# A change to a kernel

A Trainium2 kernel in raw Bass. Each change is traced through the code before it is run; then its result is given, and at the end why.

## The inputs

From the reference program:

~~~python
D_MODEL = 1024
BATCH = 1
SEQ = 256
DEPTH = 2
CTX_LEN = 256
GRID_W = 64
N_MIXERS = 4
ALPHA = (2 * DEPTH) ** 0.25
BETA = (8 * DEPTH) ** -0.25
LN_EPS = 1e-5
ATT_HEADS = 8
ATT_HEAD_DIM = D_MODEL // (2 * ATT_HEADS)
ROPE_THETA = 10000.0
Q_BLOCK = 128
POOL_WINDOWS = (2, 4, 8, 16)
POOL_GROUP = D_MODEL // len(POOL_WINDOWS)
FFT_GROUPS = 4
FFT_GROUP = D_MODEL // FFT_GROUPS
HY_BANDS = 16
HY_EMB = 2 * HY_BANDS + 1
HY_FILTER_HIDDEN = 64
HY_TARGET = 1e-2
HY_FAST = 0.3
HY_SLOW = 1.5
N_EXPERTS = 16
N_GROUPS = 4
EXPERTS_PER_GROUP = N_EXPERTS // N_GROUPS
TOP_K = 2
D_EXPERT = 1024
MOE_BLOCK = 256
kernel_name = "hybrid_diffusion_interleaved_moe_trunk"
_drawn_inputs = setup_inputs
def setup_inputs(seed: int = 0) -> dict:
    key = jax.random.key(seed)
    ks = list(jax.random.split(key, 40))
    f32 = jnp.float32
    def nrm(i, shape, s):
        return jax.random.normal(ks[i], shape, f32) * s
    nA, nB, nC, nD = n_layers_of(0), n_layers_of(1), n_layers_of(2), n_layers_of(3)
    D = D_MODEL
    return {
        "x": nrm(0, (BATCH, SEQ, D), 1.0),
        "c": nrm(1, (BATCH, D), 1.0),
        "ctx": nrm(2, (BATCH, CTX_LEN, D), 1.0),
        "c_ctx": nrm(3, (D,), 1.0),
        "mod_w": nrm(4, (DEPTH, D, 6 * D), 0.3 * D ** -0.5),
        "mod_b": nrm(5, (DEPTH, 6 * D), 0.02),
        "ln_g": 1.0 + nrm(6, (DEPTH, 2, D), 0.02),
        "ln_b": nrm(7, (DEPTH, 2, D), 0.02),
        "attn_wqkv": nrm(8, (nA, D, 3 * D), D ** -0.5),
        "attn_wo": nrm(9, (nA, D, D), BETA * D ** -0.5),
        "attn_lam": nrm(10, (nA, 4, ATT_HEAD_DIM), 0.1),
        "attn_subln": 1.0 + nrm(11, (nA, 2 * ATT_HEAD_DIM), 0.02),
        "pool_w": nrm(12, (nB, len(POOL_WINDOWS), POOL_GROUP, POOL_GROUP), BETA * POOL_GROUP ** -0.5),
        "pool_scale": 1.0 + nrm(13, (nB, D), 0.02),
        "fnet_w": nrm(14, (nC, D, D), BETA * D ** -0.5),
        "fnet_b": nrm(15, (nC, D), 0.02),
        "hy_win": nrm(16, (nD, D, 3 * D), D ** -0.5),
        "hy_bin": nrm(17, (nD, 3 * D), 0.02),
        "hy_conv_w": nrm(18, (nD, 3, 3 * D), 3 ** -0.5),
        "hy_conv_b": nrm(19, (nD, 3 * D), 0.02),
        "hy_f1": nrm(20, (nD, HY_EMB, HY_FILTER_HIDDEN), HY_EMB ** -0.5),
        "hy_fb1": nrm(21, (nD, HY_FILTER_HIDDEN), 0.02),
        "hy_f2": nrm(22, (nD, HY_FILTER_HIDDEN, HY_FILTER_HIDDEN), HY_FILTER_HIDDEN ** -0.5),
        "hy_fb2": nrm(23, (nD, HY_FILTER_HIDDEN), 0.02),
        "hy_f3": nrm(24, (nD, HY_FILTER_HIDDEN, 2 * D), 0.02),
        "hy_freq": 1.0 + nrm(25, (nD, HY_FILTER_HIDDEN), 0.02),
        "hy_skip": nrm(26, (nD, D), 0.1),
        "hy_wo": nrm(27, (nD, D, D), BETA * D ** -0.5),
        "hy_bo": nrm(28, (nD, D), 0.02),
        "router_w": nrm(29, (D, N_EXPERTS), D ** -0.5),
        "router_b": nrm(30, (N_EXPERTS,), 0.01),
        "moe_wg": nrm(31, (DEPTH, N_EXPERTS, D, D_EXPERT), D ** -0.5),
        "moe_wu": nrm(32, (DEPTH, N_EXPERTS, D, D_EXPERT), D ** -0.5),
        "moe_wd": nrm(33, (DEPTH, N_EXPERTS, D_EXPERT, D), BETA * D_EXPERT ** -0.5),
    }
def setup_inputs(seed=0):
    import zlib
    import numpy as np
    out = dict(_drawn_inputs(seed))
    spreads = {}
    factors = {}
    for name, (base, spread) in spreads.items():
        noise = np.random.default_rng([zlib.crc32(name.encode()), seed]).standard_normal(out[name].shape)
        drawn = base * np.exp(spread * noise) if base else spread * noise
        out[name] = __import__('jax').numpy.asarray(drawn.astype(out[name].dtype))
    for name, factor in factors.items():
        out[name] = (out[name] * factor).astype(out[name].dtype)
    return out
~~~

## The kernel

This version passes the check below. Parts that the changes do not touch are left out, as marked.

~~~python
import math
from contextlib import ExitStack
import concourse.bass as bass
from concourse import mybir
F32 = mybir.dt.float32
I32 = mybir.dt.int32
ALU = mybir.AluOpType
ACT = mybir.ActivationFunctionType
AX = mybir.AxisListType.X
P = 128
D = 1024
KT = D // P
TOK = 256
TT = TOK // P
NB = 512
HALF = D // 2
HEADS, HD = 8, 64
HPJ = 4
KEYS = 2 * TOK
KEYT = KEYS // P
NE, NG, EG = 16, 4, 4
SLOTS = 64
DEPTH = 2
ALPHA = (2 * DEPTH) ** 0.25
EPS = 1e-5
LAM_INIT = 0.8 - 0.6 * math.exp(-0.3 * 0)
SCALE = HD ** -0.5
NMOD = 6 * D // NB
SH1, SC1, G1, SH2, SC2, G2 = range(6)
RING = 10
SHIFT = 2
UNIT = 4096
EU = 6
BAND = P + 8
PHASE_A = ([("mod", m) for m in range(4)]
           + [(k, j) for j in range(2) for k in ("q", "k", "v")] + [("wo", 0), ("wo", 1)])
A_POS = {u: n for n, u in enumerate(PHASE_A)}
NA = len(PHASE_A)
SUMS = [(0, m) for m in range(4, NMOD)] + [(1, m) for m in range(NMOD)]
SUMS0 = NMOD - 4
NSUM = len(SUMS)
BC = [(0, m) for m in range(6)]
POOL_UNIT = NE * EU
LAYER_BASE = [0, POOL_UNIT + 1]
PAIRS = NE // 2
GROUPS = [(kind, j, t) for j in range(2) for kind, n in (("q", 2), ("k", 4), ("v", 4)) for t in range(n)]
EVAC, _n = [], {"dve": 0, "act": 0}
for _kind, _j, _t in GROUPS:
    _e = "dve" if _kind == "q" or (_kind == "k" and _t < TT) else "act"
    EVAC.append((_e, _n[_e]))
    _n[_e] += 1
QK = [g for g, (kind, _, _) in enumerate(GROUPS) if kind != "v"]
QK_N = {g: n for n, g in enumerate(QK)}
STEPS = [(j, t, h) for j in range(2) for t in range(TT) for h in range(HPJ)]
NS = len(STEPS)
FILL = {s: [] for s in range(NS + 3)}
# ... lines 57 to 60 left out
JOBS = ("lncols", "g1_0", "cols", "g1_1", "gt_0", "joint_0", "joint_1", "gt_1", "rbias")
JOB_AT = {10: (0,), 11: (1,), 12: (2, 3), 13: (4,), 14: (5,), 15: (6,), 16: (7, 8)}
JOB_BANK = (6, 6, 7, 6, 6, 7, 6, 2, 3)
C_ID, C_TRI, C_ONE, C_IOTA, C_SELL, C_SELC = (P * i for i in range(6))
C_ROW = 6 * P
C_PLUS = C_ROW + 2 * NMOD - 1
C_LT = C_PLUS + 1
C_SUM = C_LT + EG * EG
C_EPS = C_SUM + NE
C_FLAT = C_EPS + 1
C_END = C_FLAT + 1
def constants():
# ... lines 73 to 96 left out
    rope = np.ascontiguousarray(rope.reshape(TT, P, 2 * HD).transpose(1, 0, 2).reshape(P, -1))
    band = np.zeros((TOK, 4, TOK), np.float32)
    for g, win in enumerate((2, 4, 8, 16)):
        for s in range(TOK):
            lo, hi = max(s - win // 2, 0), min(s - win // 2 + win, TOK)
            band[lo:hi, g, s] = 1.0 / (hi - lo)
            band[s, g, s] -= 1.0
    c[:, C_FLAT] = np.round(band.sum(0, dtype=np.float64), 6)[0, 0]
    near = np.stack([band[0:P, :, 0:BAND], band[P:TOK, :, TOK - BAND:TOK]], 1)
    return {"consts": c, "rope": rope, "band": np.ascontiguousarray(near.reshape(P, -1))}
def trunk(nc, x, c, ctx, c_ctx, mod_w, mod_b, ln_g, ln_b, attn_wqkv, attn_wo, attn_lam, attn_subln,
          pool_w, pool_scale, router_w, router_b, moe_wg, moe_wu, moe_wd, consts, rope, band, out):
    with ExitStack() as st:
        def sb(name, n, dt=F32, p=P):
            return st.enter_context(nc.sbuf_tensor(name, [p, n], dt))
        sems = {}
        def sem(name):
            if name not in sems:
                sems[name] = st.enter_context(nc.semaphore(name))
            return sems[name]
        ring = sb("ring", RING * UNIT)
        xn = sb("xn", TT * D)
        tra = sb("tra", 2 * D)
# ... lines 120 to 132 left out
        ps = st.enter_context(nc.psum_tensor("ps", [P, 8, NB], F32))
# ... lines 134 to 145 left out
        def one(a, k, s=0):
            return a[:, s, k % 4, k // 4:k // 4 + 1]
        def xone(b, n, k):
            return xcol[:, b, n, k % 4, k // 4:k // 4 + 1]
        def slot(s):
            return ring[:, s * UNIT:(s + 1) * UNIT]
        hT = ring[:, 4 * UNIT:5 * UNIT].rearrange("p (k t) -> p k t", k=KT)
        kT = ring[:, 5 * UNIT:6 * UNIT].rearrange("p (h t) -> p h t", h=HEADS)
        vv = ring[:, 6 * UNIT:7 * UNIT].rearrange("p (t n) -> p t n", t=KEYT)
        hnat = ring[:, 6 * UNIT:7 * UNIT].rearrange("p (t n) -> p t n", t=KEYT)
        e8, e9 = 8 * UNIT, 9 * UNIT
        qT = [a.rearrange("p (h t) -> p h t", h=HPJ) for a in (ring[:, 7 * UNIT:7 * UNIT + 1024], ring[:, e9:e9 + D])]
        osb = ring[:, 7 * UNIT + 2048:8 * UNIT].rearrange("p (t n) -> p t n", t=TT)
        cin = ring[:, 7 * UNIT + 2048:8 * UNIT].rearrange("p (t n) -> p t n", t=TT)
        modc = ring[:, e8:e8 + 2 * D]
        mod = ring[:, e8 + 2 * D:e8 + 4 * D]
        nat = [ring[:, e8 + i * NB:e8 + i * NB + NB] for i in range(2)]
        rtmp = [ring[:, e8 + i * NB:e8 + i * NB + NB] for i in (2, 3)]
        gate1 = ring[:, e9 + D:e9 + 2 * D]
        small9 = ring[:, e9 + 2 * D:e9 + 3 * D]
        ybuf = ring[:, e9 + 3 * D:e9 + 4 * D]
        zbuf = [ring[:, e9:e9 + D], small9]
        pr = [work[:, b * 2 * NB:(b + 1) * 2 * NB].rearrange("p (n k) -> p n k", n=2) for b in range(2)]
        att = [tra[:, b * NB:(b + 1) * NB] for b in range(2)]
        aT = [tra[:, (2 + b) * NB:(3 + b) * NB] for b in range(2)]
        oT = [a.rearrange("p (k t) -> p k t", k=KT) for a in (ring[:, e8:e8 + D], tra[:, 0:D])]
        ropes = small9[:, 0:256].rearrange("p (t c n) -> p t c n", t=TT, c=2)
        lamb = small9[:, 256:512]
# ... lines 174 to 199 left out
        pair_b = pair[:, TT * NG * EG * EG:]
        prob = small[:, 0:32].rearrange("p (t e) -> p t e", t=TT)
        sel = small[:, 32:64].rearrange("p (t e) -> p t e", t=TT)
        wgt = small[:, 64:96].rearrange("p (t e) -> p t e", t=TT)
        rt = small[:, 128:160].rearrange("p (t e) -> p t e", t=TT)
        gs = small[:, 160:168].rearrange("p (t g) -> p t g", t=TT)
        gt2 = small[:, 168:176].rearrange("p (t g) -> p t g", t=TT)
        col = small[:, 176:186]
        def ring_slot(v):
            return (v + SHIFT) % RING, v // RING + 1
        def landed(eng, v):
            s, n = ring_slot(v)
            eng.wait_ge(sem(f"ring_loaded_{s}"), 16 * n)
        def used(eng, v):
            eng.wait_ge(sem("unit_used"), NA + v + 1)
        def early_used(eng, unit):
            eng.wait_ge(sem("unit_used"), A_POS[unit] + 1)
        def score_bank(s):
            return 0 if s in (10, 12, 14) else 2
        def group_done(eng, g):
            kind, j, t = GROUPS[g]
            if t == (1 if kind == "q" else 3):
                early_used(eng, (kind, j))
            else:
                eng.wait_ge(sem("qkv_done"), sum(1 for k2, _, t2 in GROUPS[:g + 1] if t2 != (1 if k2 == "q" else 3)))
        def mixed(eng, t, h):
            if t == 0:
                eng.wait_ge(sem("mix_done"), 2)
            else:
                early_used(eng, ("wo", h))
# ... lines 230 to 232 left out
            else:
                if h is None:
                    eng.wait_ge(sem("norm_act"), 3 * n + 3)
                eng.wait_ge(sem("norm_dve"), n + 1)
        def in_order(n, to, src):
            if n == 1:
                return to, src
            return to.rearrange("p (k f) -> p f k", k=4), src.rearrange("p (f k) -> p f k", k=4)
        def first_unit(layer, e):
            return LAYER_BASE[layer] + e * EU
        def further(eng, layer, chunk, body, first=None, end=None):
            eng.wait_ge(sem("routed"), layer + 1)
            chunks = eng.value_load(nchunk[0:1, 0:1], min_val=0, max_val=TOK // SLOTS - 1)
            with eng.If(chunks > 0):
                if first is not None:
                    first()
                with eng.Fori(0, chunks) as ci:
                    if chunk is not None:
                        chunk(ci)
                    with eng.Fori(0, NE) as e:
                        body(ci * NE + e, e)
                if end is not None:
                    end()
        def columns(w, n):
            return w[:, n * NB:(n + 1) * NB].rearrange("(k p) n -> p k n", p=P)
        def early_slot(u):
            return (u, 1) if u < 4 else (u % 2, 1 + (u - 2) // 2)
        block = st.enter_context(nc.Block())
        @block.sync
        def _(sp):
            def load(dst, src, s):
                sp.dma_start(dst, src).then_inc(s, 16)
            load(crow[0:KT], c.rearrange("a (k p) -> (a k) p", p=P), sem("c_loaded"))
            load(crow[KT:2 * KT], c_ctx.rearrange("(k p) -> k p", p=P), sem("c_loaded"))
            load(cst[:, :], consts, sem("consts_loaded"))
            for u, (kind, i) in enumerate(PHASE_A):
                if u >= 4:
                    sp.wait_ge(sem("unit_used"), u - 3 if u < 6 else u - 1)
                w, n = {"mod": (mod_w[0], i), "q": (attn_wqkv[0], i), "k": (attn_wqkv[0], 2 + i),
                        "v": (attn_wqkv[0], 4 + i), "wo": (attn_wo[0], i)}[kind]
                s, _ = early_slot(u)
                load(slot(s).rearrange("p (k n) -> p k n", k=KT), columns(w, n), sem(f"early_loaded_{s}"))
                if u == 0:
                    load(rows[0][0:NMOD, :], mod_b[0].rearrange("(m n) -> m n", n=NB), sem("rows_loaded_0"))
                if u == 3:
                    load(xn[:, :].rearrange("p (t n) -> p t n", t=TT), x[0].rearrange("(t p) n -> p t n", p=P),
                         sem("x_loaded"))
                    load(cin, ctx[0].rearrange("(t p) n -> p t n", p=P), sem("ctx_loaded"))
            def slot_free(v):
                if v < 2:
                    sp.wait_ge(sem("summed"), NSUM - 1 + v)
                elif v < 6:
                    sp.wait_ge(sem("oT_done"), 2 * TT)
                elif v == 6:
                    sp.wait_ge(sem("mix_done"), 2)
                elif v == 7:
                    normed(sp, 0, 1)
                elif v < RING:
                    sp.wait_ge(sem("unit_used"), NA - RING + v + 1)
                else:
                    used(sp, v - RING)
            def load_expert(layer, e):
                for n in range(EU):
                    v = first_unit(layer, e) + n
                    slot_free(v)
                    s, _ = ring_slot(v)
                    src = (moe_wg, moe_wu, moe_wd)[n // 2][layer, e, (n % 2) * HALF:(n % 2 + 1) * HALF, :]
                    load(slot(s).rearrange("p (k n) -> p k n", k=4), src.rearrange("(p k) n -> p k n", p=P),
                         sem(f"ring_loaded_{s}"))
            def further_loads(layer):
                def body(n, e):
                    used(sp, first_unit(layer, NE) - 1)
                    sp.wait_ge(sem(f"x{layer}_down"), n + 1)
                    for u in range(EU):
                        w = (moe_wg, moe_wu, moe_wd)[u // 2][layer]
                        src = w[bass.ds(e, 1), (u % 2) * HALF:(u % 2 + 1) * HALF, :].rearrange("e (p k) n -> p (e k) n", p=P)
                        load(slot(u).rearrange("p (k n) -> p k n", k=4), src, sem(f"x{layer}_loaded"))
                further(sp, layer, None, body, end=lambda: sp.wait_ge(sem("further_done"), layer + 1))
            for layer in range(DEPTH):
                for e in range(NE):
                    load_expert(layer, e)
                further_loads(layer)
                if layer == 0:
                    slot_free(POOL_UNIT)
                    s, _ = ring_slot(POOL_UNIT)
                    load(slot(s)[:, 0:2048].rearrange("p (k n) -> p k n", k=KT),
                         pool_w[0].rearrange("g (k p) n -> p (g k) n", p=P), sem("pool_loaded"))
                    load(slot(s)[:, 2048:2048 + TT * 4 * BAND], band, sem(f"ring_loaded_{s}"))
            for t in range(TT):
                for h in range(2):
                    sp.wait_ge(sem("out_ready"), 2 * t + h + 1)
                    load(out[0, t * P:(t + 1) * P, h * NB:(h + 1) * NB], xn[:, t * D + h * NB:t * D + (h + 1) * NB],
                         sem("stored"))
            sp.wait_ge(sem("stored"), 16 * 2 * TT)
        @block.gpsimd
        def _(pool):
            for n, (layer, m) in enumerate(SUMS):
                s = 2 + n % 2
                if n < 2:
                    pool.wait_ge(sem("unit_used"), s + 1)
                else:
                    pool.wait_ge(sem("summed"), n - 1)
                pool.dma_start(slot(s).rearrange("p (k n) -> p k n", k=KT), columns(mod_w[layer], m))\
                    .then_inc(sem(f"sum_loaded_{n % 2}"), 16)
            pool.wait_ge(sem("job_out"), 7)
            pool.wait_ge(sem("pool_loaded"), 16)
            pw = slot(ring_slot(POOL_UNIT)[0])[:, 0:2048].rearrange("p (g k n) -> p g k n", g=4, k=2)
            for g in range(4):
                gate = joint[:, g * TOK:(g + 1) * TOK].unsqueeze(1).to_broadcast([P, 2, TOK])
                nc.gpsimd.tensor_tensor(pw[:, g], pw[:, g], gate, ALU.mult).then_inc(sem("pool_gated"), 1)
        @block.tensor
        def _(pe):
            mm = nc.tensor.matmul
            def bank(b, p0=0, p1=P, n0=0, n1=NB):
                return ps[p0:p1, b, n0:n1]
            def turn_blocks(b, src, n=4):
                for k in range(n):
                    last = nc.tensor.transpose(bank(b, 0, P, k * P, k * P + P), src[:, k * P:k * P + P], ident)
                return last
            def early(unit):
                s, n = early_slot(A_POS[unit])
                pe.wait_ge(sem(f"early_loaded_{s}"), 16 * n)
                return slot(s).rearrange("p (k n) -> p k n", k=KT)
            def pick(row, m=P):
                return cst[0:NMOD, C_ID + row:C_ID + row + 1].to_broadcast([NMOD, m])
# ... lines 358 to 363 left out
            for m in range(4 + 1):
                if m < 4:
# ... lines 366 to 368 left out
                    for r in range(2):
                        for g in range(4):
                            k = 4 * r + g
                            last = mm(bank(3 * (m % 2), 32 * g, 32 * g + 32), cs[:, 32 * k:32 * k + 32], w[:, k, :],
                                      start=(r == 0), stop=(r == 1), skip_group_check=True)
                    last.then_inc(sem("unit_used"), 1)
                if m:
                    n = m - 1
# ... lines 377 to 395 left out
            for i in range(KEYT):
                pe.wait_ge(sem("hnat_ready"), i + 1)
                for b in range(2):
                    part = 2 * i + b
                    if part >= 4:
                        pe.wait_ge(sem("hT_copied"), part - 3)
                    turn_blocks(4 + part % 4, hnat[:, i, b * NB:(b + 1) * NB]).then_inc(sem("hT_done"), 1)
            pe.wait_ge(sem("hT_copied"), 2 * KEYT)
            def out_of_psum(g):
                e, n = EVAC[g]
                pe.wait_ge(sem(f"qkv_out_{e}"), n + 1)
            def group(g):
# ... lines 408 to 411 left out
                for k in range(KT):
                    last = mm(bank(g % 2), hT[:, k, t * P:t * P + P], w[:, k, :], start=(k == 0), stop=(k == KT - 1))
                last.then_inc(sem("unit_used" if t == (1 if kind == "q" else 3) else "qkv_done"), 1)
            def turn(g):
                if g in QK_N:
# ... lines 417 to 440 left out
            def turn_probs(s):
                pe.wait_ge(sem("att_ready"), s + 1)
                if s:
                    pe.wait_ge(sem("aT_copied"), s)
                turn_blocks(4, att[s % 2]).then_inc(sem("aT_done"), 1)
# ... lines 446 to 457 left out
            def turn_heads(t):
                pe.wait_ge(sem("o_normed"), t + 1)
                if t == 0:
                    pe.wait_ge(sem("job_out"), 7)
                for b in range(2):
                    turn_blocks((6, 4)[t] + b, osb[:, t, b * NB:(b + 1) * NB]).then_inc(sem("oT_done"), 1)
            def project(t, h):
                wo = early(("wo", h))
                pe.wait_ge(sem("oT_copied"), 2 * (t + 1))
                for k in range(KT):
                    last = mm(bank(2 * t + h), oT[t][:, k, :], wo[:, k, :], start=(k == 0), stop=(k == KT - 1))
                last.then_inc(sem("unit_used" if t else "mix_done"), 1)
            def columns_of(bk, sources):
                c0 = 0
# ... lines 472 to 540 left out
            NT_BANK = (4, 6, 5, 7)
            def keep_clock(bk, n):
                for _ in range(n):
                    mm(bank(bk), ident, cst[:, 0:NB], start=True, stop=True, skip_group_check=True)
            def open_sums(t, k, start):
                to = bank(2 * t + k // 4)
                to = to.rearrange("p (f k) -> p k f", k=4) if start else to.rearrange("p (k f) -> p k f", k=4)
                return mm(to[:, k % 4, :], xT8[:, k, t * P:t * P + P], ident, start=start and k % 4 == 0, stop=True,
                          skip_group_check=True)
            def route(layer):
                n = 2 * layer
                for part in range(2 * TT):
                    t, b = part // 2, part % 2
                    normed(pe, n, t, b)
                    turn_blocks(NT_BANK[part], xn[:, t * D + b * NB:t * D + (b + 1) * NB]).then_inc(sem("nT_done"), 1)
                    if part == 1:
                        keep_clock(NT_BANK[2], 3)
                keep_clock(0, 1)
# ... lines 559 to 573 left out
                    pe.wait_ge(sem("xT8_act"), (KT + 4) * layer + k + 1)
# ... lines 575 to 577 left out
                tri, every = cst[:, C_TRI:C_TRI + P], cst[:, C_ONE:C_ONE + P]
                for lhs, t, c, first, end in ((tri, 0, 0, 1, 1), (every, 0, 1, 1, 0), (tri, 1, 1, 0, 1),
                                              (every, 0, 2, 1, 0), (every, 1, 2, 0, 1)):
                    last = mm(bank(6, 0, P, NE * c, NE * c + NE), lhs, sel[:, t, :], start=bool(first), stop=bool(end),
                              skip_group_check=True)
                last.then_inc(sem("rank_done"), 1)
            def gather(bk, b, slots=P):
                for k in range(4):
                    for t in range(TT):
                        c0 = t * D + b * NB + k * P
                        last = mm(bank(bk, 0, P, k * P, k * P + slots), xn[:, c0:c0 + P], sgat[:, t, 0:slots],
                                  start=(t == 0), stop=(t == TT - 1), skip_group_check=True)
                return last
            def two_halves(b, lhs, w, k0):
                for k in range(4):
                    for h in range(2):
                        last = mm(ps[SLOTS * h:SLOTS * h + SLOTS, b, :], lhs(k0 + k), w[:, k, h * NB:(h + 1) * NB],
                                  start=(k0 + k == 0), stop=(k0 + k == KT - 1), skip_group_check=True)
                return last
            def scatter(sw):
                for t in range(TT):
                    for h in range(2):
                        last = mm(bank(2 * t + h), sw[SLOTS * h:SLOTS * h + SLOTS, t * P:t * P + P],
                                  ysb[SLOTS * h:SLOTS * h + SLOTS, :], start=False, stop=True, skip_group_check=True)
                return last
            def turn_hidden():
                every = hmid.rearrange("p (f k) -> p k f", k=4)
                for k in range(4):
                    last = nc.tensor.transpose(bank(7, 0, P, k * P, k * P + P), every[:, k, :], ident)
                return last
            def turn_weights():
                for t in range(TT):
                    last = nc.tensor.transpose(bank(4, 0, P, t * P, t * P + P), ssc[:, t, :], ident)
                return last
            def slots_in(pb, e2):
                return lambda k: xg[pb][:, k, SLOTS * e2:SLOTS * e2 + SLOTS]
            def h_tile(k):
                return hTt[:, k % 4, SLOTS * (k // 4):SLOTS * (k // 4) + SLOTS]
            def ring_unit(v):
                landed(pe, v)
                return slot(ring_slot(v)[0]).rearrange("p (k n) -> p k n", k=4)
            def last_row(bk, row):
                return mm(bank(bk), cst[32:48, C_ID + 32 + row:C_ID + 33 + row].to_broadcast([16, P]), lnrows,
                          start=True, stop=True)
            def expert(layer, e):
                q, v, pr_, e2 = NE * layer + e, first_unit(layer, e), e // 2, e % 2
                gq = 2 * PAIRS * layer
                x_in = slots_in(pr_ % 2, e2)
                pe.wait_ge(sem("xg_copied"), 4 * (gq + 2 * pr_ + 1))
                pe.wait_ge(sem("swT_copied"), q + 1)
                for b in range(2):
                    for n in range(2):
                        if e2 == 0 and (b, n) == (0, 1):
                            pe.wait_ge(sem("xg_copied"), 4 * (gq + 2 * pr_ + 2))
                        two_halves(4 + b, x_in, ring_unit(v + 2 * b + n), 4 * n).then_inc(sem("unit_used"), 1)
                if pr_ + 1 < PAIRS:
                    pe.wait_ge(sem("sgat_ready"), PAIRS * layer + pr_ + 2)
                    gather(6, e2).then_inc(sem("gather_done"), 1)
                elif layer == DEPTH - 1:
                    last_row(6, 6 + e2).then_inc(sem("lng_spread"), 1)
                pe.wait_ge(sem("h_ready"), q + 1)
                turn_hidden().then_inc(sem("hT_turned"), 1)
                if e + 1 < NE:
                    pe.wait_ge(sem("ssc_ready"), q + 2)
                    turn_weights().then_inc(sem("sw_turned"), 1)
                pe.wait_ge(sem("hTt_copied"), q + 1)
                if pr_ + 1 < PAIRS:
                    pe.wait_ge(sem("xg_copied"), 4 * (gq + 2 * (pr_ + 1) + e2 + 1))
                elif layer == DEPTH - 1:
                    pe.wait_ge(sem("lng_copied"), e2 + 1)
                for n in range(2):
                    two_halves(6, h_tile, ring_unit(v + 4 + n), 4 * n).then_inc(sem("unit_used"), 1)
                pe.wait_ge(sem("ys_ready"), q + 1)
                scatter(swT[e % 2]).then_inc(sem("scattered"), 1)
            def further_experts(layer):
                def body(n, e):
                    pe.wait_ge(sem(f"x{layer}_sel"), n + 1)
                    for b in range(2):
                        gather(6 + b, b, SLOTS)
                    turn_weights().then_inc(sem(f"x{layer}_gathered"), 1)
                    pe.wait_ge(sem(f"x{layer}_in"), n + 1)
                    pe.wait_ge(sem(f"x{layer}_loaded"), n * (16 * EU) + 16 * EU)
                    for b in range(2):
                        for u in range(2):
                            last = two_halves(4 + b, slots_in(0, 0), slot(2 * b + u).rearrange("p (k n) -> p k n", k=4),
                                              4 * u)
                    last.then_inc(sem(f"x{layer}_up"), 1)
                    pe.wait_ge(sem(f"x{layer}_h"), n + 1)
                    turn_hidden().then_inc(sem(f"x{layer}_turned"), 1)
                    pe.wait_ge(sem(f"x{layer}_hT"), n + 1)
                    for u in range(2):
                        last = two_halves(6, h_tile, slot(4 + u).rearrange("p (k n) -> p k n", k=4), 4 * u)
                    last.then_inc(sem(f"x{layer}_down"), 1)
                    pe.wait_ge(sem(f"x{layer}_ys"), n + 1)
                    scatter(swT[0]).then_inc(sem(f"x{layer}_scattered"), 1)
                def first():
                    pe.drain().then_inc(sem(f"x{layer}_down"), 1)
                    pe.drain().then_inc(sem(f"x{layer}_scattered"), 1)
                further(pe, layer, None, body, first)
                pe.drain().then_inc(sem("further_done"), 1)
            def pool_layer():
                v = POOL_UNIT
                pe.wait_ge(sem("pool_loaded"), 16)
                landed(pe, v)
                w = slot(ring_slot(v)[0])
                pw = w[:, 0:2048].rearrange("p (k n) -> p k n", k=KT)
                bd = w[:, 2048:2048 + TT * 4 * BAND].rearrange("p (t g n) -> p t g n", t=TT, g=4)
                keep_clock(5, 4)
                for t in range(TT):
                    s0 = 0 if t == 0 else TOK - BAND
                    normed(pe, 1, t)
                    for k in range(KT):
                        last = mm(bank(4 + k // 2, 0, P, k % 2 * TOK + s0, k % 2 * TOK + s0 + BAND),
                                  xn[:, t * D + k * P:t * D + k * P + P], bd[:, t, k // 2, :],
                                  start=(t == 0 and k % 2 == 0), stop=(t == 1), skip_group_check=True)
                        if t == 1 and k % 2 == 1:
                            last.then_inc(sem("poolT_done"), 1)
                for k in range(KT):
                    for t in range(TT):
                        last = nc.tensor.transpose(bank(k // 2, 0, P, k % 2 * TOK + t * P, k % 2 * TOK + t * P + P),
                                                   xn[:, t * D + k * P:t * D + k * P + P], ident)
                    if k % 2 == 1:
                        last.then_inc(sem("xT8_turned"), 1)
                pe.wait_ge(sem("pool_gated"), 4)
                for t in range(TT):
                    for h in range(2):
                        pe.wait_ge(sem("poolT_act"), 2 * h + 2)
                        pe.wait_ge(sem("poolT_dve"), 2 * h + 2)
                        if h == 0:
                            pe.wait_ge(sem("xT8_dve"), 2 * t + 2)
                        else:
                            pe.wait_ge(sem("xT8_act"), KT + 2 * t + 2)
                        for k in range(4 * h, 4 * h + 4):
                            last = mm(bank(2 * t + h, 0, P, k // 2 % 2 * TOK, (k // 2 % 2 + 1) * TOK),
                                      poolT[:, k, t * P:t * P + P], pw[:, k, :],
                                      start=(k % 4 == 0), stop=True, skip_group_check=True)
                        if (t, h) == (1, 1):
                            last.then_inc(sem("unit_used"), 1)
                        pe.wait_ge(sem("xT8_act"), KT + 2 * h + 2)
                        pe.wait_ge(sem("xT8_dve"), 2 * h + 2)
                        for k in range(4 * h, 4 * h + 4):
                            last = open_sums(t, k, False)
                        last.then_inc(sem("pooled"), 1)
            for layer in range(DEPTH):
                route(layer)
                pe.wait_ge(sem("sgat_ready"), PAIRS * layer + 1)
                for b in range(2):
# ... lines 725 to 735 left out
        def _(act):
            def bank(b, n0=0, n1=NB):
                return ps[:, b, n0:n1]
            def load(dst, src, s):
                act.dma_start(dst, src).then_inc(sem(s), 16)
            load(small9[:, 0:256], rope, "attn_small_loaded")
            load(lamb, attn_lam[0].rearrange("a b -> (a b)").partition_broadcast(P), "attn_small_loaded")
            load(subln, attn_subln[0].partition_broadcast(P), "attn_small_loaded")
            for b in range(2):
                load(rw[:, P * b:P * b + P].rearrange("p (k n) -> p k n", k=4)[:, :, 0:NE],
                     router_w[HALF * b:HALF * b + HALF, :].rearrange("(p k) n -> p k n", p=P), "router_loaded")
            load(rb[:, 0:NE], router_b.partition_broadcast(P), "router_loaded")
            load(rows[1][0:NMOD, :], mod_b[1].rearrange("(m n) -> m n", n=NB), "rows_loaded_1")
            load(rows[0][32:40, :], ln_g.rearrange("a b (m n) -> (a b m) n", n=NB), "lnrows_loaded")
            load(rows[0][40:48, :], ln_b.rearrange("a b (m n) -> (a b m) n", n=NB), "lnrows_loaded")
            act.wait_ge(sem("pscale_cleared"), 1)
            load(pscale[2 * G1:2 * G1 + 2, :], pool_scale[0].rearrange("(m n) -> m n", n=NB), "pscale_loaded")
            act.wait_ge(sem("c_loaded"), 32)
            nc.scalar.activation(csig, crow, ACT.Sigmoid).then_inc(sem("csig_ready"), 1)
            for m in range(4):
                act.wait_ge(sem("modc_done"), m + 1)
                nc.scalar.copy(modc[:, m * NB:(m + 1) * NB], bank(2 + 4 * (m % 2))).then_inc(sem("modc_ready"), 1)
            for part in range(2 * KEYT):
                i, b = part // 2, part % 2
                act.wait_ge(sem("hT_done"), part + 1)
                nc.scalar.copy(hT[:, 4 * b:4 * b + 4, i * P:i * P + P],
                               bank(4 + part % 4).rearrange("p (k t) -> p k t", k=4)).then_inc(sem("hT_copied"), 1)
            def evacuate(g):
                kind, j, t = GROUPS[g]
# ... lines 765 to 791 left out
            def heads_std(t):
                act.wait_ge(sem("ss_ready"), t + 1)
                nc.scalar.activation(ors[:, t, :], ss[:, t, :], ACT.Sqrt).then_inc(sem("ostd_ready"), 1)
            def copy_heads(t):
                for b in range(2):
                    act.wait_ge(sem("oT_done"), 2 * t + b + 1)
                    nc.scalar.copy(oT[t][:, 4 * b:4 * b + 4, :],
                                   bank((6, 4)[t] + b).rearrange("p (k t) -> p k t", k=4)).then_inc(sem("oT_copied"), 1)
# ... lines 800 to 827 left out
            def std(n, t):
                act.wait_ge(sem("var_ready"), TT * n + t + 1)
                m_ = mv[:, 6 * t:6 * t + 6]
                nc.scalar.activation(m_[:, 3:4], m_[:, 1:2], ACT.Sqrt, bias=cst[:, C_EPS:C_EPS + 1])\
                    .then_inc(sem("std_ready"), 1)
# ... lines 833 to 839 left out
            def norms(n):
                std(n, 0)
                norm(n, 0, 0)
                norm(n, 0, 1)
                std(n, 1)
                norm(n, 1, 0)
            def warm(func):
                nc.scalar.activation(mv[:, 5:6], cst[:, C_EPS:C_EPS + 1], func)
            def residual(n, k, src):
                return nc.scalar.activation(xT8[:, k, :], src, ACT.Identity, bias=xone(1, n, k), scale=xone(0, n, k))
            def gathered(layer, i, bk, b):
                act.wait_ge(sem("gather_done"), 2 * PAIRS * layer + i + 1)
                for k in range(4):
                    kk = 4 * b + k
                    nc.scalar.activation(xg[i // 2 % 2][:, kk, :], bank(bk, k * P, k * P + P), ACT.Identity,
                                         bias=one(bcol[2 * layer], kk, 1), scale=one(acol[2 * layer], kk, 1))\
                        .then_inc(sem("xg_copied"), 1)
            def expert(layer, e):
                v = first_unit(layer, e)
                used(act, v + 1)
                nc.scalar.activation(sig, bank(4), ACT.Sigmoid).then_inc(sem("sig_ready"), 1)
                if e // 2 + 1 < PAIRS:
                    gathered(layer, 2 * (e // 2 + 1) + e % 2, 6, e % 2)
                elif layer == DEPTH - 1:
                    h = e % 2
                    act.wait_ge(sem("lng_spread"), h + 1)
                    nc.scalar.copy(joint[:, h * NB:(h + 1) * NB], bank(6)).then_inc(sem("lng_copied"), 1)
            def further_experts(layer):
                def body(n, e):
                    act.wait_ge(sem(f"x{layer}_up"), n + 1)
                    nc.scalar.activation(sig, bank(4), ACT.Sigmoid).then_inc(sem(f"x{layer}_sig"), 1)
                further(act, layer, None, body)
# ... lines 872 to 883 left out
                    residual(n, k, nT[:, k, :]).then_inc(sem("xT8_act"), 1)
# ... lines 885 to 887 left out
                    residual(n, k, nT[:, k, :]).then_inc(sem("xT8_act"), 1)
# ... lines 889 to 905 left out
                            residual(1, k, bank(bk, c0, c0 + TOK)).then_inc(sem("xT8_act"), 1)
# ... lines 907 to 909 left out
        def _(dve):
            v_ = nc.vector
            chain = [0]
            def link(ins):
                chain[0] += 1
                ins.then_inc(sem("dve_chain"), 1)
                dve.wait_ge(sem("dve_chain"), chain[0])
            def bank(b, n0=0, n1=NB):
                return ps[:, b, n0:n1]
# ... lines 919 to 928 left out
            def broadcast_out(b, bk):
                layer, m = BC[b]
                dve.wait_ge(sem("bc_done"), b + 1)
                plus = 1.0 if m // 2 == SC1 else 0.0
                v_.tensor_scalar(mod[:, m * NB:(m + 1) * NB], bank(bk), plus, None, ALU.add).then_inc(sem("mod_ready"), 1)
# ... lines 934 to 944 left out
            def unit_sum(n):
                dve.wait_ge(sem(f"sum_loaded_{n % 2}"), 16 * (n // 2 + 1))
                if n >= 2:
                    dve.wait_ge(sem("row_done"), n - 1)
                w = slot(2 + n % 2).rearrange("p (k n) -> p k n", k=KT)
                acc = modp[:, (n % 2) * NB:(n % 2 + 1) * NB]
                for k in range(KT):
# ... lines 952 to 1064 left out
            def scaled_router(layer):
                four = lambda a: a[:, :].rearrange("p (h q n) -> p h q n", h=2, q=4)
                a_ = acol[2 * layer][:, 1].rearrange("p q h -> p h q").unsqueeze(3).to_broadcast([P, 2, 4, 32])
                v_.tensor_tensor(four(rwa[layer]), four(rw), a_, ALU.mult).then_inc(sem("rw_ready"), 1)
# ... lines 1069 to 1106 left out
            def spread(n, t):
                v_.bn_aggr(mv[:, 6 * t:6 * t + 2], stat[:, 12 * t:12 * t + 12]).then_inc(sem("var_ready"), 1)
            def stats(t, h, src):
                return v_.bn_stats(stat[:, 12 * t + 6 * h:12 * t + 6 * h + 6], src)
# ... lines 1111 to 1160 left out
            def rank_of(e, t):
                return small[:, bass.ds(e + (128 + NE * t), 1)]
            def pick_rows(e, e2):
                for t in range(TT):
                    last = v_.tensor_scalar(sgat[:, t, SLOTS * e2:SLOTS * e2 + SLOTS], iota[:, 0:SLOTS], rank_of(e, t), None,
                                            ALU.is_equal)
                return last
            def pick_weights(e):
                for t in range(TT):
                    last = v_.tensor_scalar(ssc[:, t, :], iota, rank_of(e, t), small[:, bass.ds(e + (64 + NE * t), 1)],
                                            ALU.is_equal, ALU.mult)
                return last
# ... lines 1173 to 1226 left out
            def weights_out(q):
                dve.wait_ge(sem("sw_turned"), q + 1)
                v_.tensor_copy(swT[q % 2], bank(4, 0, TT * P)).then_inc(sem("swT_copied"), 1)
            def expert(layer, e):
                q, v = NE * layer + e, first_unit(layer, e)
                if e % 2 == 0 and e + 2 < NE:
                    dve.wait_ge(sem("gather_done"), 2 * PAIRS * layer + e + 2)
                    pick_rows(e + 2, 0)
                    pick_rows(e + 3, 1).then_inc(sem("sgat_ready"), 1)
                if e + 1 < NE:
                    dve.wait_ge(sem("sw_turned"), q + 1)
                    pick_weights(e + 1).then_inc(sem("ssc_ready"), 1)
                dve.wait_ge(sem("sig_ready"), q + 1)
                v_.tensor_tensor(hmid, bank(4), sig, ALU.mult).then_inc(sem("silu_ready"), 1)
                dve.wait_ge(sem("silu_ready"), q + 1)
                used(dve, v + 3)
                v_.tensor_tensor(hmid, hmid, bank(5), ALU.mult).then_inc(sem("h_ready"), 1)
                dve.wait_ge(sem("hT_turned"), q + 1)
                v_.tensor_copy(work[:, NB:2 * NB], bank(7)).then_inc(sem("hTt_copied"), 1)
                if e + 1 < NE:
                    weights_out(q + 1)
                used(dve, v + 5)
                v_.tensor_tensor(ysb, bank(6), gt[layer], ALU.mult).then_inc(sem("ys_ready"), 1)
            def further_experts(layer):
                x_ = f"x{layer}_"
                ci_now = [0]
                def chunk(ci):
                    ci_now[0] = ci
                    v_.tensor_scalar(small[:, 128:160], small[:, 128:160], -float(SLOTS), None, ALU.add)\
                        .then_inc(sem(x_ + "shifted"), 1)
                def body(n, e):
                    dve.wait_ge(sem(x_ + "shifted"), ci_now[0] + 1)
                    dve.wait_ge(sem(x_ + "scattered"), n + 1)
                    pick_rows(e, 0)
                    pick_weights(e).then_inc(sem(x_ + "sel"), 1)
                    dve.wait_ge(sem(x_ + "gathered"), n + 1)
                    for k in range(KT):
                        last = v_.tensor_scalar(xg[0][:, k, 0:SLOTS], bank(6 + k // 4, k % 4 * P, k % 4 * P + SLOTS),
                                                one(acol[2 * layer], k, 1), one(bcol[2 * layer], k, 1), ALU.mult, ALU.add)
                    v_.tensor_copy(swT[0], bank(4, 0, TT * P)).then_inc(sem(x_ + "in"), 1)
                    dve.wait_ge(sem(x_ + "sig"), n + 1)
                    v_.tensor_tensor(hmid, bank(4), sig, ALU.mult).then_inc(sem(x_ + "silu"), 1)
                    dve.wait_ge(sem(x_ + "silu"), n + 1)
                    v_.tensor_tensor(hmid, hmid, bank(5), ALU.mult).then_inc(sem(x_ + "h"), 1)
                    dve.wait_ge(sem(x_ + "turned"), n + 1)
                    v_.tensor_copy(work[:, NB:2 * NB], bank(7)).then_inc(sem(x_ + "hT"), 1)
                    dve.wait_ge(sem(x_ + "down"), n + 2)
                    v_.tensor_tensor(ysb, bank(6), gt[layer], ALU.mult).then_inc(sem(x_ + "ys"), 1)
                dve.wait_ge(sem("scattered"), NE * (layer + 1))
                further(dve, layer, chunk, body, end=lambda: dve.wait_ge(sem("further_done"), layer + 1))
            def pool_layer():
                sums_norm(1, lambda t, h: None)
                for j, (what, k) in enumerate((("p", 0), ("p", 1), ("x", 0), ("x", 1), ("p", 4), ("p", 5), ("x", 4), ("x", 5))):
                    bk, c0 = k // 2, k % 2 * TOK
                    if what == "p":
                        dve.wait_ge(sem("poolT_done"), bk + 1)
                        v_.tensor_scalar(poolT[:, k, :], bank(4 + bk, c0, c0 + TOK), one(acol[1], k), flat[:, k:k + 1],
                                         ALU.mult, ALU.add).then_inc(sem("poolT_dve"), 1)
                    else:
                        dve.wait_ge(sem("xT8_turned"), bk + 1)
                        v_.tensor_scalar(xT8[:, k, :], bank(bk, c0, c0 + TOK), xone(0, 1, k), xone(1, 1, k), ALU.mult, ALU.add)\
                            .then_inc(sem("xT8_dve"), 1)
                sums_norm(2, lambda t, h: dve.wait_ge(sem("pooled"), 2 * t + h + 1))
# ... lines 1290 to 1298 left out
_INS = ["x", "c", "ctx", "c_ctx", "mod_w", "mod_b", "ln_g", "ln_b", "attn_wqkv", "attn_wo", "attn_lam", "attn_subln",
        "pool_w", "pool_scale", "router_w", "router_b", "moe_wg", "moe_wu", "moe_wd"]
def kernel(**inputs):
    import concourse.bacc as bacc
# ... lines 1303 to 1308 left out
    for name, a in given.items():
        arrays[f"in_{name}"] = a
        args.append(nc.dram_tensor(f"in_{name}", a.shape, mybir.dt.from_np(a.dtype), kind="ExternalInput").ap())
    args.append(nc.dram_tensor("out_latent", (1, TOK, D), F32, kind="ExternalOutput").ap())
# ... lines 1313 to 1316 left out
~~~

## The check

Each version is built for the chip and then run in the instruction-level simulator with its race detector on. The run must end, and the outputs must be finite and agree with the reference within bounds. A version can fail by a data race, a semaphore race, a deadlock, NaN or inf, wrong values, a read of memory that it has not written, or a refusal by the build. The simulator fills memory that was never written with NaN and refuses most reads of bytes that still belong to an earlier tile. The race detector takes semaphore waits and drains, with what follows from them, as order. Queue order serves between TensorE's matmuls and transposes, except in the row-tile case below; on another engine it does not order a compute instruction's write after an earlier compute instruction's read, whatever the distance. It also counts as data races, when nothing orders them, two engines on one PSUM bank and 32-partition quadrant, reads included; two matmuls from different row tiles of one tiling mode into one bank and quadrant; and two Pool instructions in which different Q7 cores both read or both write the same 16 partitions, the cores being counted from each operand's start partition. A wait on an engine's compute instruction covers its earlier compute instructions. Most reads of SBUF or PSUM bytes last written under another tensor's name are refused, padding included.

## Change 1, to the kernel above

~~~diff
--- before.py
+++ after.py
@@ -31,6 +31,8 @@
 SHIFT = 2
 UNIT = 4096
 EU = 6
+HALVES = 2 * RING
+PARTS = 2 * EU
 BAND = P + 8
 PHASE_A = ([("mod", m) for m in range(4)]
            + [(k, j) for j in range(2) for k in ("q", "k", "v")] + [("wo", 0), ("wo", 1)])
@@ -40,8 +42,8 @@
 SUMS0 = NMOD - 4
 NSUM = len(SUMS)
 BC = [(0, m) for m in range(6)]
-POOL_UNIT = NE * EU
-LAYER_BASE = [0, POOL_UNIT + 1]
+POOL_UNIT = NE * PARTS
+LAYER_BASE = [0, POOL_UNIT + 2]
 PAIRS = NE // 2
 GROUPS = [(kind, j, t) for j in range(2) for kind, n in (("q", 2), ("k", 4), ("v", 4)) for t in range(n)]
 EVAC, _n = [], {"dve": 0, "act": 0}
@@ -206,7 +208,9 @@
         gt2 = small[:, 168:176].rearrange("p (t g) -> p t g", t=TT)
         col = small[:, 176:186]
         def ring_slot(v):
-            return (v + SHIFT) % RING, v // RING + 1
+            return (v + 2 * SHIFT) % HALVES, v // HALVES + 1
+        def half_slot(s):
+            return ring[:, s * UNIT // 2:(s + 1) * UNIT // 2]
         def landed(eng, v):
             s, n = ring_slot(v)
             eng.wait_ge(sem(f"ring_loaded_{s}"), 16 * n)
@@ -239,7 +243,7 @@
                 return to, src
             return to.rearrange("p (k f) -> p f k", k=4), src.rearrange("p (f k) -> p f k", k=4)
         def first_unit(layer, e):
-            return LAYER_BASE[layer] + e * EU
+            return LAYER_BASE[layer] + e * PARTS
         def further(eng, layer, chunk, body, first=None, end=None):
             eng.wait_ge(sem("routed"), layer + 1)
             chunks = eng.value_load(nchunk[0:1, 0:1], min_val=0, max_val=TOK // SLOTS - 1)
@@ -278,7 +282,8 @@
                     load(xn[:, :].rearrange("p (t n) -> p t n", t=TT), x[0].rearrange("(t p) n -> p t n", p=P),
                          sem("x_loaded"))
                     load(cin, ctx[0].rearrange("(t p) n -> p t n", p=P), sem("ctx_loaded"))
-            def slot_free(v):
+            def slot_free(part):
+                v = part // 2
                 if v < 2:
                     sp.wait_ge(sem("summed"), NSUM - 1 + v)
                 elif v < 6:
@@ -290,15 +295,16 @@
                 elif v < RING:
                     sp.wait_ge(sem("unit_used"), NA - RING + v + 1)
                 else:
-                    used(sp, v - RING)
+                    used(sp, part - HALVES)
             def load_expert(layer, e):
-                for n in range(EU):
+                for n in range(PARTS):
                     v = first_unit(layer, e) + n
                     slot_free(v)
                     s, _ = ring_slot(v)
-                    src = (moe_wg, moe_wu, moe_wd)[n // 2][layer, e, (n % 2) * HALF:(n % 2 + 1) * HALF, :]
-                    load(slot(s).rearrange("p (k n) -> p k n", k=4), src.rearrange("(p k) n -> p k n", p=P),
-                         sem(f"ring_loaded_{s}"))
+                    i, k0 = n // 2, n % 2 * 2
+                    src = (moe_wg, moe_wu, moe_wd)[i // 2][layer, e, (i % 2) * HALF:(i % 2 + 1) * HALF, :]
+                    load(half_slot(s).rearrange("p (k n) -> p k n", k=2),
+                         src.rearrange("(p k) n -> p k n", p=P)[:, k0:k0 + 2, :], sem(f"ring_loaded_{s}"))
             def further_loads(layer):
                 def body(n, e):
                     used(sp, first_unit(layer, NE) - 1)
@@ -315,9 +321,10 @@
                 if layer == 0:
                     slot_free(POOL_UNIT)
                     s, _ = ring_slot(POOL_UNIT)
-                    load(slot(s)[:, 0:2048].rearrange("p (k n) -> p k n", k=KT),
-                         pool_w[0].rearrange("g (k p) n -> p (g k) n", p=P), sem("pool_loaded"))
-                    load(slot(s)[:, 2048:2048 + TT * 4 * BAND], band, sem(f"ring_loaded_{s}"))
+                    load(half_slot(s).rearrange("p (k n) -> p k n", k=KT),
+                         pool_w[0].rearrange("g (k p) n -> p (g k) n", p=P), sem(f"ring_loaded_{s}"))
+                    slot_free(POOL_UNIT + 1)
+                    load(half_slot(s + 1)[:, 0:TT * 4 * BAND], band, sem(f"ring_loaded_{s + 1}"))
             for t in range(TT):
                 for h in range(2):
                     sp.wait_ge(sem("out_ready"), 2 * t + h + 1)
@@ -335,8 +342,8 @@
                 pool.dma_start(slot(s).rearrange("p (k n) -> p k n", k=KT), columns(mod_w[layer], m))\
                     .then_inc(sem(f"sum_loaded_{n % 2}"), 16)
             pool.wait_ge(sem("job_out"), 7)
-            pool.wait_ge(sem("pool_loaded"), 16)
-            pw = slot(ring_slot(POOL_UNIT)[0])[:, 0:2048].rearrange("p (g k n) -> p g k n", g=4, k=2)
+            landed(pool, POOL_UNIT)
+            pw = half_slot(ring_slot(POOL_UNIT)[0]).rearrange("p (g k n) -> p g k n", g=4, k=2)
             for g in range(4):
                 gate = joint[:, g * TOK:(g + 1) * TOK].unsqueeze(1).to_broadcast([P, 2, TOK])
                 nc.gpsimd.tensor_tensor(pw[:, g], pw[:, g], gate, ALU.mult).then_inc(sem("pool_gated"), 1)
@@ -588,8 +595,8 @@
                         last = mm(bank(bk, 0, P, k * P, k * P + slots), xn[:, c0:c0 + P], sgat[:, t, 0:slots],
                                   start=(t == 0), stop=(t == TT - 1), skip_group_check=True)
                 return last
-            def two_halves(b, lhs, w, k0):
-                for k in range(4):
+            def two_halves(b, lhs, w, k0, count=4):
+                for k in range(count):
                     for h in range(2):
                         last = mm(ps[SLOTS * h:SLOTS * h + SLOTS, b, :], lhs(k0 + k), w[:, k, h * NB:(h + 1) * NB],
                                   start=(k0 + k == 0), stop=(k0 + k == KT - 1), skip_group_check=True)
@@ -615,7 +622,7 @@
                 return hTt[:, k % 4, SLOTS * (k // 4):SLOTS * (k // 4) + SLOTS]
             def ring_unit(v):
                 landed(pe, v)
-                return slot(ring_slot(v)[0]).rearrange("p (k n) -> p k n", k=4)
+                return half_slot(ring_slot(v)[0]).rearrange("p (k n) -> p k n", k=2)
             def last_row(bk, row):
                 return mm(bank(bk), cst[32:48, C_ID + 32 + row:C_ID + 33 + row].to_broadcast([16, P]), lnrows,
                           start=True, stop=True)
@@ -626,10 +633,10 @@
                 pe.wait_ge(sem("xg_copied"), 4 * (gq + 2 * pr_ + 1))
                 pe.wait_ge(sem("swT_copied"), q + 1)
                 for b in range(2):
-                    for n in range(2):
-                        if e2 == 0 and (b, n) == (0, 1):
+                    for n in range(4):
+                        if e2 == 0 and (b, n) == (0, 2):
                             pe.wait_ge(sem("xg_copied"), 4 * (gq + 2 * pr_ + 2))
-                        two_halves(4 + b, x_in, ring_unit(v + 2 * b + n), 4 * n).then_inc(sem("unit_used"), 1)
+                        two_halves(4 + b, x_in, ring_unit(v + 4 * b + n), 2 * n, 2).then_inc(sem("unit_used"), 1)
                 if pr_ + 1 < PAIRS:
                     pe.wait_ge(sem("sgat_ready"), PAIRS * layer + pr_ + 2)
                     gather(6, e2).then_inc(sem("gather_done"), 1)
@@ -645,8 +652,8 @@
                     pe.wait_ge(sem("xg_copied"), 4 * (gq + 2 * (pr_ + 1) + e2 + 1))
                 elif layer == DEPTH - 1:
                     pe.wait_ge(sem("lng_copied"), e2 + 1)
-                for n in range(2):
-                    two_halves(6, h_tile, ring_unit(v + 4 + n), 4 * n).then_inc(sem("unit_used"), 1)
+                for n in range(4):
+                    two_halves(6, h_tile, ring_unit(v + 8 + n), 2 * n, 2).then_inc(sem("unit_used"), 1)
                 pe.wait_ge(sem("ys_ready"), q + 1)
                 scatter(swT[e % 2]).then_inc(sem("scattered"), 1)
             def further_experts(layer):
@@ -677,11 +684,11 @@
                 pe.drain().then_inc(sem("further_done"), 1)
             def pool_layer():
                 v = POOL_UNIT
-                pe.wait_ge(sem("pool_loaded"), 16)
                 landed(pe, v)
-                w = slot(ring_slot(v)[0])
-                pw = w[:, 0:2048].rearrange("p (k n) -> p k n", k=KT)
-                bd = w[:, 2048:2048 + TT * 4 * BAND].rearrange("p (t g n) -> p t g n", t=TT, g=4)
+                landed(pe, v + 1)
+                s, _ = ring_slot(v)
+                pw = half_slot(s).rearrange("p (k n) -> p k n", k=KT)
+                bd = half_slot(s + 1)[:, 0:TT * 4 * BAND].rearrange("p (t g n) -> p t g n", t=TT, g=4)
                 keep_clock(5, 4)
                 for t in range(TT):
                     s0 = 0 if t == 0 else TOK - BAND
@@ -712,7 +719,7 @@
                                       poolT[:, k, t * P:t * P + P], pw[:, k, :],
                                       start=(k % 4 == 0), stop=True, skip_group_check=True)
                         if (t, h) == (1, 1):
-                            last.then_inc(sem("unit_used"), 1)
+                            last.then_inc(sem("unit_used"), 2)
                         pe.wait_ge(sem("xT8_act"), KT + 2 * h + 2)
                         pe.wait_ge(sem("xT8_dve"), 2 * h + 2)
                         for k in range(4 * h, 4 * h + 4):
@@ -856,7 +863,7 @@
                         .then_inc(sem("xg_copied"), 1)
             def expert(layer, e):
                 v = first_unit(layer, e)
-                used(act, v + 1)
+                used(act, v + 3)
                 nc.scalar.activation(sig, bank(4), ACT.Sigmoid).then_inc(sem("sig_ready"), 1)
                 if e // 2 + 1 < PAIRS:
                     gathered(layer, 2 * (e // 2 + 1) + e % 2, 6, e % 2)
@@ -1239,13 +1246,13 @@
                 dve.wait_ge(sem("sig_ready"), q + 1)
                 v_.tensor_tensor(hmid, bank(4), sig, ALU.mult).then_inc(sem("silu_ready"), 1)
                 dve.wait_ge(sem("silu_ready"), q + 1)
-                used(dve, v + 3)
+                used(dve, v + 7)
                 v_.tensor_tensor(hmid, hmid, bank(5), ALU.mult).then_inc(sem("h_ready"), 1)
                 dve.wait_ge(sem("hT_turned"), q + 1)
                 v_.tensor_copy(work[:, NB:2 * NB], bank(7)).then_inc(sem("hTt_copied"), 1)
                 if e + 1 < NE:
                     weights_out(q + 1)
-                used(dve, v + 5)
+                used(dve, v + 11)
                 v_.tensor_tensor(ysb, bank(6), gt[layer], ALU.mult).then_inc(sem("ys_ready"), 1)
             def further_experts(layer):
                 x_ = f"x{layer}_"
~~~

### Trace

**Step 1. The hunks, in order.**
- Constants: `HALVES = 20` and `PARTS = 12`. `POOL_UNIT` goes from 96 to 192, and `LAYER_BASE` from [0, 97] to [0, 194].
- `ring_slot` now works modulo 20 with shift 4. `half_slot` is a new view of 2048 columns. Semaphores `ring_loaded_0..19` replace `ring_loaded_0..9`.
- `first_unit` steps by 12.
- `slot_free` takes a part and halves it for the early cases.
- `load_expert` makes twelve DMAs per expert.
- The pool loads go to two half slots, and `pool_loaded` disappears.
- The Pool engine waits through `landed`.
- `two_halves` gains `count`; `ring_unit` is halved; the expert loops run four trips.
- `pool_layer` has new views and waits, and `unit_used` rises by 2.
- The `used` arguments on ScalarE and VectorE become v+3, v+7 and v+11.

**Step 2. Does the half-slot map cover the same bytes as before?**
`ring[:, s * UNIT // 2:(s + 1) * UNIT // 2]` gives s*2048 to (s+1)*2048. Parts 0 and 1 map to halves 4 and 5, which together are old slot 2. Parts 14 and 15 map to 18 and 19, old slot 9. Parts 16 to 19 map to 0 to 3, old slots 0 and 1. The highest column is 20*2048 = 40960 = `RING * UNIT`. The ring does not grow.

**Step 3. First-lap guards.**
With `v = part // 2`, parts 0..3 wait on `summed` (slots 2, 3) and parts 4..11 on `oT_done` (slots 4..7). Parts 12, 13 wait on `mix_done` (slot 8), and parts 14, 15 on `normed(sp, 0, 1)`, whose body is partly left out but whose arguments do not change. Parts 16, 17 wait for `unit_used` >= 12-10+8+1 = 11, which is the end of ("wo",0) in slot 0. Parts 18, 19 wait for 12, the end of ("wo",1) in slot 1. Each half inherits its old slot's guard.

**Step 4. Later laps.**
`used(sp, part - HALVES)`: part 20 goes to half 4 and waits for `unit_used` >= 12+0+1, which part 0's matmuls raise. Middle: part 100 goes to half 4 and waits for part 80, also (80+4)%20 = 4. Last: part 385 goes to half 9 and waits for part 365, also half 9. The landed count for half 4 at part 100 is 100//20+1 = 6, and its loads are parts 0, 20, 40, 60, 80, 100, which is six. For part 16 (half 0) it is 1, the first load there.

Could two loads on one semaphore overlap? Load n+1 follows `unit_used` of a matmul that followed `landed` for load n, so 16n is met by one set of increments only.

**Step 5. Does `unit_used` advance once per part, in part order?**
`expert` increments four times for b=0 (v..v+3), four for b=1 (v+4..v+7) and four in the down loop (v+8..v+11). Layer 0 gives 12+192 = 204. The pool layer adds 2, making 206. Layer 1 starts at part 194, whose first increment makes 207 = 12+194+1. This agrees with `used`. Total 398; `ring_loaded` already reached 320 in the passing version, so values of that size are in use there.

**Step 6. Weight order.**
For n = 0..11, `i, k0 = n // 2, n % 2 * 2`. Parts 0, 1 are gate, rows 0..511, k 0..1 and 2..3; parts 2, 3 are gate rows 512..1023. Parts 4..7 are up and 8..11 down. The matmul uses `lhs(2n + k)`, so part 1 takes lhs 2, 3; part 2 takes 4, 5; part 3 takes 6, 7. Before, lhs 4n+k met k of half n, the same pairing. `start` holds only at k0+k = 0 and `stop` only at 7, reached at n=3, k=1.
The source slice is [128, 2, 1024], and the destination view of 2048 columns with k=2 has the same shape. The outer dimension stays 128.

**Step 7. The second gather's wait.**
At e2 = 0 the wait moves from (0,1) to (0,2), which is lhs 4: the first tile of the second `gathered`, whose `kk = 4 * b + k`. Part 1 reads only tiles 2 and 3, covered by the first wait.

**Step 8. Consumers of the banks.**
ScalarE reads bank 4 after `used(act, v + 3)`, the part carrying stop for b=0. VectorE reads bank 5 after v+7, and bank 6 after v+11. Does any consumer overlap a PE write into the same bank? Bank 4 is next written by `turn_weights`, behind `h_ready`, which follows both readers. Bank 6 takes the down products after `xg_copied` or `lng_copied` wherever a gather or `last_row` has written it, unchanged; in layer 0's last pair neither wait stands, and PE has already waited for the previous expert's `ys_ready`.

**Step 9. Runtime further experts.**
`further_loads` still writes `slot(0..5)`, halves 0..11, after `used(sp, first_unit(layer, NE) - 1)`: part 191, then 385. The body calls `two_halves` with default count 4 on `slot(...)` with k=4. Full views remain consistent there, and `further_done` holds SP before the next ring load.

**Step 10. Pool layer addresses.**
`ring_slot(192)` = (196%20, 10) = half 16, so s+1 = 17, and `ring_slot(193)` = (17, 10). `pool_w` needs 8*256 = 2048 columns, exactly a half; the band needs 2*4*136 = 1088. Loads on half 16 are parts 12, 32, ..., 192: ten, matching 160. Half 17: 13, ..., 193: ten. The guards are parts 172 and 173, the previous owners.

**Step 11. The Pool engine sharing `ring_loaded_16`.**
Can its early wait for 160 be met by another load? The first nine loads give 144, so only the tenth meets it. The eleventh, part 212, needs `used(sp, 192)`, which follows PE's wait on `pool_gated` 4, which follows the Pool wait. The in-place multiply writes only half 16; the band matmuls read half 17. PE reads `pw` after `pool_gated`. Closed by `pe.wait_ge(sem("pool_gated"), 4)`.

**Step 12. The jump by 2.**
`last.then_inc(sem("unit_used"), 2)` moves 204 to 206. Waits for 205 and 206 (parts 212 and 213) are both met by this one increment, and both halves have been read by then, since the band matmuls precede it on PE. Is 2 legal? The Trainium skill's overview page lists compute semaphores as incrementing by 1. Whether the builder or simulator rejects 2 is not shown by any printed line, so it stays a risk without a proven failure.

**Step 13. Removed and added names.**
All printed uses of `pool_loaded` go: one increment and two waits. Ten ring semaphores come and one goes. The printed names, counting both layers' fourteen `x` names, stay below the 256 on the core, of which some are reserved. The left-out layer loops (around 725 and 1290) cannot be checked for further unit numbers.

**Step 14. Weighing.**
No race, stale read or count mismatch follows from the printed lines. The riskiest new access is the Pool engine's in-place gating of half 16, closed by `landed(pool, POOL_UNIT)` at 160 and by `pool_gated`. The remaining doubt is the compute increment of 2, which would be a build refusal. The forecast is a pass.

Verdict before the run: it passes the check (chance of passing: 86 in 100).

### Result

The version passed the check. It also gave the right result on a Trainium2 chip.

## Why change 1 passed

A near version failed with a data race:

~~~text
RaceCondition: Single-core race (core 0)
WRITE(ring) without proper synchronization with prior op READ(ring) which is PE instruction #1733, but this WRITE is only synchronized with PE instructions through #1728. The current op is SDMA packets on HWDGE queue of SP (qSPDynamicHW) engines 0,1,2,3,4,5,6,7,8,9,10,11,12,13,14,15 (#230 on engine 0).
Prior Instruction I-3481 :  PE Matmult wait:S[xT8_act]>=12 out=[dt.float32@ps_set+1536:[[4096, 128], [1, 256]]] in=[dt.float32@ring_set+33792:[[40960, 128], [1, 256]], dt.float32@tra_set+1152:[[2048, 128], [1, 128]]] start_tensor_calc=True stop_tensor_calc=True tile_size=(128, 128) tile_position=(0, 0) 
[cut]
~~~

From that version to this one:

~~~diff
--- before.py
+++ after.py
@@ -719,6 +719,6 @@
                                       poolT[:, k, t * P:t * P + P], pw[:, k, :],
                                       start=(k % 4 == 0), stop=True, skip_group_check=True)
-                        if t == 1:
-                            last.then_inc(sem("unit_used"), 1)
+                        if (t, h) == (1, 1):
+                            last.then_inc(sem("unit_used"), 2)
                         pe.wait_ge(sem("xT8_act"), KT + 2 * h + 2)
                         pe.wait_ge(sem("xT8_dve"), 2 * h + 2)
~~~

The easiest place to break is the release of the pool layer's two half slots. Unit 192 (`pool_w`) lies in half 16 and unit 193 (the band) in half 17. `used` turns a count of `unit_used` into permission to overwrite: part 212, which reloads half 16, waits for 12 + 192 + 1 = 205, and part 213 waits for 206. The count stands at 204 when `pool_layer` begins.

The passing version takes it from 204 to 206 at once, under `if (t, h) == (1, 1):` with `last.then_inc(sem("unit_used"), 2)`, on the last matmul that reads `pw`.

The near version added 1 at (1, 0) and 1 at (1, 1). The value 205 then came while `pw[:, 4:8]` was still to be read. Its message fits: the reader reads `ring_set+33792`, that is 16·2048 + 4·256, so k = 4. It writes `ps_set+1536`, bank 3, so t = 1, h = 1. PE #1728 is likely the last matmul of (1, 0): four `open_sums` matmuls lie between it and #1733. The overwriting DMA is likely part 212; the message prints no part number.

The message and the code decide the case: a write needs order after every earlier read. Before change 1, one unit and one increment at (1, 1) gave the same protection.

The trace in hindsight. The forecast was right. Step 12 decided it: it recounts 204 to 206, the waits of parts 212 and 213, and that both halves have been read by then. It did not spell out that k = 4 to 7 are read only at h = 1, the fact on which the near version fails. Step 14 called the in-place gating of half 16 the riskiest access; that access is sound, but the release of the same half was the tighter spot.

The open doubt of step 12, whether a TensorE increment of 2 is accepted, is settled for this kernel: it built, passed the simulator and gave the right result on the chip. Step 3 rested on the partly unseen `normed`, and step 13 left unseen layer loops open; the pass agrees with both.

To carry over. When a buffer is split into parts released by one counting semaphore, check that no increment lets the count reach a part's release value before the last matmul reading that part, here the k = 4 to 7 reads at (1, 1).
